# A change to a kernel

A Trainium2 kernel in raw Bass. Each change is traced through the code before it is run; then its result is given, and at the end why.

## The inputs

From the reference program:

~~~python
D_MODEL = 2048
BATCH = 1
SEQ = 256
DEPTH = 1
GRID_W = 64
CTX_LEN = 256
Q_BLOCK = 128
HEAD_DIM = 128
BRANCH_W = 512
N_BRANCHES = 4
MIX_W = N_BRANCHES * BRANCH_W
A_HEADS = 4
A_KV_HEADS = 2
B_HEADS = 4
NA_KH = 8
NA_KW = 16
C_HEADS = 4
C_KV_HEADS = 2
WINDOW = 128
D_HEADS = 4
MLA_KV_RANK = 512
MLA_NOPE = 128
MLA_ROPE = 64
MLA_V = 128
MLA_QK = MLA_NOPE + MLA_ROPE
ROPE_THETA = 10000.0
EPS = 1e-6
IN_SPLITS = (
    A_HEADS * HEAD_DIM, A_KV_HEADS * HEAD_DIM, A_KV_HEADS * HEAD_DIM, BRANCH_W,
    B_HEADS * HEAD_DIM, B_HEADS * HEAD_DIM, B_HEADS * HEAD_DIM, BRANCH_W,
    C_HEADS * HEAD_DIM, C_KV_HEADS * HEAD_DIM, C_KV_HEADS * HEAD_DIM, BRANCH_W,
    D_HEADS * MLA_QK, MLA_KV_RANK, MLA_ROPE, BRANCH_W,
)
IN_COLS = sum(IN_SPLITS)
PLE_DIM = 256
SSM_HEAD_DIM = 64
SSM_INNER = D_MODEL
SSM_HEADS = SSM_INNER // SSM_HEAD_DIM
SSM_GROUPS = 4
SSM_STATE = 128
SSM_CONV = 4
SSM_CHUNK = 128
SSM_HPG = SSM_HEADS // SSM_GROUPS
ATT_HEAD_DIM = 64
FFN_CONV = 3
def setup_inputs(seed=0):
    out = dict(first_inputs(seed))
    for name, value in second_inputs(seed + 1).items():
        if name != "x":
            out[name + "_2"] = value
    return out
def setup_inputs(seed=0):
    import zlib
    import numpy as np
    out = dict(_drawn_inputs(seed))
    spreads = {}
    factors = {'ctx': 3.539,
     'norm_g': 8.0,
     'b_ada': 8.0,
     'a_q_g': 8.0,
     'a_k_g': 8.0,
     'b_q_g': 8.0,
     'b_k_g': 8.0,
     'b_rpb': 8.0,
     'c_q_g': 8.0,
     'c_k_g': 8.0,
     'c_sink': 8.0,
     'd_q_g': 8.0,
     'd_k_g': 8.0,
     'd_kv_g': 8.0,
     'd_w_uk': 6.962,
     'attn_norm_g_2': 3.142,
     'conv_b_2': 28.072,
     'd_skip_2': 200.0,
     'ssm_norm_g_2': 37.776,
     'q_norm_g_2': 67.683,
     'k_norm_g_2': 8.0,
     'sinks_2': 200.0,
     'ffn_norm_g_2': 13.317,
     'ffn_conv_b_2': 13.267,
     'ple_norm_g_2': 200.0,
     'ple_post_g_2': 200.0}
    for name, (base, spread) in spreads.items():
        noise = np.random.default_rng([zlib.crc32(name.encode()), seed]).standard_normal(out[name].shape)
        drawn = base * np.exp(spread * noise) if base else spread * noise
        out[name] = __import__('jax').numpy.asarray(drawn.astype(out[name].dtype))
    for name, factor in factors.items():
        out[name] = (out[name] * factor).astype(out[name].dtype)
    return out
~~~

## The kernel

This version passes the check below. Parts that the changes do not touch are left out, as marked.

~~~python
from contextlib import ExitStack
import numpy as np
import concourse.bass as bass
from concourse import mybir
F32 = mybir.dt.float32
FR = mybir.dt.float32r
I32 = mybir.dt.int32
ALU = mybir.AluOpType
ACT = mybir.ActivationFunctionType
AX = mybir.AxisListType.X
P = 128
D = 2048
NT = 2
KD = D // P
# ... lines 15 to 19 left out
RING = 4
ADA_RING = 11
W = 512
A0, B0, C0, D0 = 0, 1536, 3584, 5120
CKV, DROPE, DG = 5888, 6400, 6464
JOBS1 = [(512, 512, 4, 0), (0, 512, 2, None), (1024, 512, 2, None),
# ... lines 26 to 29 left out
JOBS2 = ([(5152, 512, "T"), (5120, 32, "N")] + [(c, 512, "T") for c in range(5664, 8224, 512)]
# ... lines 31 to 77 left out
def build(nc, a, out):
    ctx = ExitStack()
    with ctx:
        BASE = 16512
        def at(name, off, shape, dt=F32):
            return nc.alloc_sbuf_tensor_at(name, list(shape), dt, offset=BASE + 4 * off)
        def sem(name):
            return ctx.enter_context(nc.semaphore(name))
# ... lines 86 to 93 stand in the diff
        SEL = at("sel", 52440, [P, 2])
        ST = at("st", 52576, [P, 632])
# ... lines 96 to 98 left out
        ADA = [at(f"ada_ring{i}", o, [P, 1024]) for i, o in enumerate(
            (24576, 25600, 26624, 37888, 38912, 39936, 40960, 41984, 49984, 48448, 47104))]
        GW = [at(f"gate_w{i}", o, [P, 1024]) for i, o in enumerate((40960, 47936))]
        GACC = [at(f"gate_acc{i}", o, [P, W]) for i, o in enumerate((41984, 48960, 22528, 25152))]
# ... lines 103 to 107 left out
        PX = at("px", 35840, [P, NT, IN1])
        PC = at("pc", 20480, [P, NT, PCW])
# ... lines 110 to 130 left out
        H = at("h", 43008, [P, NT, D])
        GATE = at("gate", 47104, [P, D])
# ... lines 133 to 139 stand in the diff
        CV = at("conv_tmp", 37888, [P, 2, 4, 256])
        CVE = at("conv_tanh", 39936, [P, 2, 4, 256])
# ... lines 142 to 149 left out
        MR = [at(f"m_ring{i}", o, [P, 4, P]) for i, o in enumerate((51032, 51544, 8192))]
        RR = [at(f"r_ring{i}", o, [P, 4, P]) for i, o in enumerate((47104, 47616, 43008, 43520))]
# ... lines 152 to 154 left out
        KC2 = at("const2", 50000, [P, 5 * P])
        FRQ = at("freq", 50640, [P, 8])
# ... lines 157 to 169 stand in the diff
        UX = at("up_x", 51032, [P, 4, 256])
        FC = at("ffn_cols", 50176, [P, 352])
        FROW = at("ffn_rows", 50528, [P, 3, P])
        PIN = at("p_in", 47104, [P, NT, 256])
        PXH, PXL = at("p_hi", 49152, [P, 512], FR), at("p_lo", 49664, [P, 512], FR)
# ... lines 175 to 177 left out
        bank = [ctx.enter_context(nc.psum_tensor(f"bank{i}", [P, 512], F32)) for i in range(8)]
# ... lines 179 to 196 left out
        w_in = [sem(f"w_loaded{i}") for i in range(RING)]
        hi_ready = sem("hi_ready")
        lo_ready = sem("lo_ready")
        tile_used = sem("tile_used")
# ... lines 201 to 246 left out
        g_ready, e_ready, ff_ready, ff_hi, ff_lo = (sem("ffn_g"), sem("ffn_exp"), sem("ffn_product"),
# ... lines 248 to 261 left out
        N_IN1, J_IN1 = 0, 8
        N_KV, J_KV = N_IN1 + 15 * 8, J_IN1 + 15
        N_O1, J_O1 = N_KV + 4, J_KV + 2
        N_IN2, J_IN2 = N_O1 + 32, J_O1 + 4
        N_O2, J_O2 = N_IN2 + 16 * 8 + 1, J_IN2 + 17
        N_PP, J_PP = N_O2 + 64, J_O2 + 4
        N_UP, J_UP = N_PP + 4, J_PP + 4
        N_DN, J_DN = N_UP + 22 * 8, J_UP + 22
        N_PG, J_PG = N_DN + 4 * 22, J_DN + 4
        N_END = N_PG + 32
        R_X, R_KV, R_O1, R_IN2, R_O2, R_PP, R_UP, R_PG = 0, 16, 20, 28, 36, 52, 53, 61
        TILES, LAST = [], {}
        def banks_of(j):
            return bank[0:4] if j % 2 == 0 else bank[4:8]
# ... lines 276 to 283 left out
        def kv_banks(j):
            return banks_of(j + 1)
# ... lines 286 to 298 left out
        PP_BANKS = ((0, 1), (2, 3), (0, 1), (7, 4))
        def round_bank(r):
            if r < R_O1:
                return bank[6 + r % 2]
            if R_O1 <= r < R_IN2 or R_O2 <= r < R_PP:
                return bank[(2, 4, 5)[r - R_O2] if 0 <= r - R_O2 < 3 else (2, 6, 7, 3)[r % 4]]
            return bank[((4, 5, 6, 7) if R_UP <= r < R_PG else (2, 3, 6, 7))[r % 4]]
# ... lines 306 to 325 left out
        IN1_T, KV_T, O1_T, IN2_T, O2_T, DN_T, PP_T, PG_T = (tiles_of(x) for x in
                                                            ("in1", "kv", "o1", "in2", "o2", "dn", "pp", "pg"))
        for n, (jj, g) in enumerate(IN1_ORDER):
# ... lines 329 to 331 left out
        for first, jobs in ((N_KV, KV_T), (N_O1, O1_T),
                            (N_IN2, IN2_T), (N_O2, O2_T), (N_PP, PP_T), (N_UP, [[(0, 0, 2, 0, W)] * 8] * 22),
                            (N_DN, DN_T), (N_PG, PG_T)):
# ... lines 335 to 421 left out
        def norm_rounds(gain, base=0):
# ... lines 423 to 425 left out
        def row_rounds(src, gain, base):
            return [([src[:, t, (2 * r + i) * P:(2 * r + i + 1) * P] for i in range(2) for t in range(NT)],
                     [(256 * i, 256 * i + 256, COLS[:, gain + 2 * r + i:gain + 2 * r + i + 1], None) for i in range(2)]
                     if gain is not None else [(0, 512, None, None)], base + 512 * r)
                    for r in range(src.shape[2] // 256)]
        ROUNDS = {
            R_X: [([H0N[:, t, k * P:(k + 1) * P] for t in range(NT)] + [CX[:, t, k * P:(k + 1) * P] for t in range(NT)],
                   [(256 * w, 256 * w + 256, SB[:, k, w:w + 1], BB[:, k, w:w + 1]) for w in range(2)], 512 * k)
                  for k in range(KD)],
            R_KV: [([PX[:, t, CKV + k * P:CKV + (k + 1) * P] for t in range(NT)]
# ... lines 436 to 447 stand in the diff
                if not first:
                    sp.wait_ge(lo_ready, n - (RING - 1))
                sp.dma_start(dst, src).then_inc(w_in[slot], 16)
            def load_tile(n, tile):
                w, r0, k, c, width = tile
                load(n, raw[:, n % RING, 0:k * width].rearrange("p (k n) -> p k n", k=k),
                     w[r0:r0 + k * P, c:c + width].rearrange("(k p) n -> p k n", p=P), n % RING, n < RING)
            def load_wide(n, k, slot, w, r0, col):
                load(n, raw[:, slot, :].rearrange("p (k n) -> p k n", k=2),
                     w[r0:r0 + 256, bass.ds(col, W)].rearrange("(k p) n -> p k n", p=P), slot)
            for n in range(N_ADA):
                slot = n % ADA_RING
# ... lines 460 to 463 left out
                sp.dma_start(ADA[slot][:, :].rearrange("p (k n) -> p k n", k=2),
                             ada_tile(n).rearrange("(k p) n -> p k n", p=P)).then_inc(ada_in[slot], 16)
# ... lines 466 to 474 left out
            for n in range(6, N_KV):
                jj, g = IN1_ORDER[n]
# ... lines 477 to 496 left out
            for j in range(4):
                sp.wait_ge(evac, J_PG + j + 1)
                sp.dma_start(out[0, :, j * W:(j + 1) * W].rearrange("(t p) n -> p t n", p=P),
                             H[:, :, j * W:(j + 1) * W]).then_inc(s_out, 16)
            sp.wait_ge(s_out, 64)
        @block.gpsimd
        def _(g):
# ... lines 504 to 568 left out
            g.wait_ge(tile_used, N_KV)
# ... lines 570 to 578 left out
            g.dma_start(H[:, :, :], a["x"][0].rearrange("(t p) n -> p t n", p=P)).then_inc(s_h, 16)
# ... lines 580 to 586 left out
            g.wait_ge(evac, J_IN2)
            g.dma_start(h_dram, H[:, :, :]).then_inc(s_hs, 16)
# ... lines 589 to 594 left out
            g.dma_start(H[:, :, :], h_dram).then_inc(s_h, 16)
# ... lines 596 to 605 left out
            g.wait_ge(tile_used, N_PG)
# ... lines 607 to 613 left out
        def _(act):
            own = Chain(act, a_own)
            def hi(n, slot, size, count):
                act.wait_ge(w_in[slot], count)
                if not (isinstance(n, int) and n < RING):
                    act.wait_ge(tile_used, n - (RING - 1))
                nc.scalar.activation(whi[:, slot, 0:size], raw[:, slot, 0:size], ACT.Copy).then_inc(hi_ready, 1)
# ... lines 621 to 623 left out
            def copy(dst, src):
                return nc.scalar.activation(dst, src, ACT.Copy)
            def phase(first, end, copy_out, later=None, moving=None, begin=None):
                for n in range(begin or first + 2, end + 2):
# ... lines 628 to 630 left out
                    if n - 2 in LAST:
                        act.wait_ge(tile_used, n - 1)
# ... lines 633 to 639 left out
            def one_round(first, k):
                r, (_, pieces, place) = first + k, ROUNDS[first][k]
                act.wait_ge(tr, r + 1)
                if pieces[0][3] is not None and r % 2 == 1:
                    if r >= 2:
                        act.wait_ge(xl_ready, r - 1)
                    for c0, c1, scale, shift in pieces:
                        ins = nc.scalar.activation(TMP[:, 1, c0:c1], round_bank(r)[:, c0:c1], ACT.Identity, scale=scale,
                                                   bias=shift)
                    own(ins)
# ... lines 650 to 656 stand in the diff
                        ins = nc.scalar.activation(dst, src, ACT.Copy, scale=scale)
                    else:
                        ins = nc.scalar.activation(dst, src, ACT.Identity, scale=scale, bias=shift)
                ins.then_inc(xh_ready, 1)
            def job_squares(first, junk):
                def f(j, back):
                    k = j - first
                    if back != (4 if k < 3 else 3):
                        return
                    act.wait_ge(evac, j + 1)
                    for t in range(NT):
                        ins = nc.scalar.activation(junk[:, 0:W], H[:, t, k * W:(k + 1) * W], ACT.Square,
                                                   accum_out=ST[:, 112 + 4 * t + k:113 + 4 * t + k])
                        if t == 0 or k < 3:
                            own(ins)
                    if k == 3:
                        ins.then_inc(sums, 1)
                return f
            def groups(first, todo, b0=6):
                for k, (src, dst) in enumerate(todo, first):
# ... lines 677 to 681 left out
                    copy(dst, b).then_inc(ht_copied, 1)
# ... lines 683 to 693 left out
            def copy_pt(u, buf):
# ... lines 695 to 697 left out
                copy(buf[:, u % 2, :], bank[2 + u % 2][:, :]).then_inc(pt_copied, 1)
# ... lines 699 to 719 left out
            for n in range(N_ADA):
                if n % 8 == 7:
# ... lines 722 to 725 left out
                    copy(MOD[:, j % 4, :], bank[4][:, :]).then_inc(evac, 1)
# ... lines 727 to 740 left out
            def out_in1(j):
                c, w, nt, pc = JOBS1[j - J_IN1]
# ... lines 743 to 748 left out
                for tt in range(nt):
                    dst = PX[:, tt, c:c + w] if tt < NT else PC[:, tt - NT, pc:pc + w]
# ... lines 751 to 795 left out
            act.wait_ge(tile_used, N_O1)
            out_kv(J_KV + 1)
            attend1(8, 32, True)
            def gate_rows(j):
                if j == J_O1:
                    for k in range(4):
                        act.wait_ge(s_gp, k + 1)
                        copy(GATE[:, k * W:(k + 1) * W], bank[(2, 3, 6, 7)[k]][:, :]).then_inc(s_gt, 1)
# ... lines 804 to 808 left out
            def out_in2(j):
# ... lines 810 to 813 left out
                if kind == "N":
                    copy(DTF[0:32, :], b[0][0:32, 0:256]).then_inc(dt_rows, 1)
# ... lines 816 to 821 left out
                for t in range(NT):
                    if c < 2048:
                        dst = Z[:, t, c:c + w]
                    elif c < 7200:
                        dst = Q2[:, t, c - 5152:c - 5152 + w]
                    else:
                        dst = KV2[:, t, c - 7200:c - 7200 + w]
                    ins = nc.scalar.activation(dst, b[t][:, 0:w], ACT.Copy, scale=ST[:, 40 + t:41 + t])
                ins.then_inc(evac, 1)
            def later_in2(j, back):
# ... lines 832 to 838 left out
                if j == J_IN2 and back == 4:
                    act.wait_ge(rb_ps, 1)
                    copy(RB[:, :], bank[2][:, 0:256]).then_inc(rb_ready, 1)
# ... lines 842 to 880 left out
            def states_step(i):
# ... lines 882 to 889 left out
                if i in (22, 23):
                    for k in (2 * i - 44, 2 * i - 43):
                        act.wait_ge(st_ps, k + 1)
                        copy(PREV[:, k * W:(k + 1) * W], bank[(2, 3, 6, 7)[k]][:, :]).then_inc(st_ready, 1)
# ... lines 894 to 900 left out
            def qk_copy(k):
                act.wait_ge(ht, HT_Q + k + 1)
                b = bank[4 + k % 2][:, :].rearrange("p (a c) -> p a c", a=2)
                if k < 8:
                    copy(Q_GROUPS[k][1], b).then_inc(ht_copied, 1)
                else:
                    g = k - 8
                    copy(KT2[:, 2 * g:2 * g + 2, :], b).then_inc(ht_copied, 1)
# ... lines 909 to 924 left out
            for b in range(16):
# ... lines 926 to 939 left out
                if b == 11:
                    act.wait_ge(z_done, 4)
                    copy(IDR[:, :], ID[:, :])
                    copy(MKR[:, 0:256], KC2[:, 0:256]).then_inc(s_mr, 1)
# ... lines 944 to 949 left out
            for u in range(32, 56):
                if u + 1 < 56:
                    prob2(u + 1)
                if u not in PT_BY_DVE:
                    copy_pt(u, PT2)
# ... lines 955 to 961 stand in the diff
                b, c = PP_BANKS[j - J_PP], (j - J_PP) * W
                act.wait_ge(tile_used, N_PP + j - J_PP + 1)
                for t in range(NT):
                    ins = copy(PE_[:, t, c:c + W], bank[b[t]][:, :])
# ... lines 966 to 972 stand in the diff
            out_pp(J_PP + 1)
            split(N_UP + 1)
            one_round(R_UP, 0)
            one_round(R_UP, 1)
            out_pp(J_PP + 2)
            out_pp(J_PP + 3)
            GB, UB = banks_of(J_UP), banks_of(J_UP + 1)
            def low_half(b4, used):
                act.wait_ge(tile_used, used)
# ... lines 982 to 984 left out
            for n in range(N_UP + 2, N_UP + 16):
# ... lines 986 to 990 left out
                if n == N_UP + 15:
                    act.wait_ge(g_ready, 1)
                    nc.scalar.activation(EG[:, :, :], AG[:, :, :], ACT.Tanh, scale=0.5).then_inc(e_ready, 1)
            with act.Fori(0, 10) as i:
                for k in range(16):
                    n = N_UP + 16 + k
                    hi(i * 16 + n, n % RING, 1024, i * 64 + 16 * (n // RING + 1))
                    if k == 1:
                        act.wait_ge(g_ready, i + 1)
# ... lines 1000 to 1006 stand in the diff
                    if k == 15:
                        act.wait_ge(g_ready, i + 2)
                        act.wait_ge(ff_lo, i + 1)
                        nc.scalar.activation(EG[:, :, :], AG[:, :, :], ACT.Tanh, scale=0.5).then_inc(e_ready, 1)
            for n in range(N_DN, N_DN + 9):
                split(n)
# ... lines 1013 to 1019 stand in the diff
                    if back in (5, 7):
                        one_round(R_PG, 2 * (j - J_DN) + (back - 5) // 2)
            phase(N_DN + 2, N_PG, lambda j: None, later_dn, begin=N_DN + 9)
            job_squares(J_DN, JUNK3)(J_DN + 3, 3)
            for n in range(N_PG + 2, N_PG + 5):
                split(n)
            one_round(R_PG, 6)
            one_round(R_PG, 7)
# ... lines 1028 to 1044 left out
        def _(dve):
            own = Chain(dve, v_own)
            tt_, ts_, stt = nc.vector.tensor_tensor, nc.vector.tensor_scalar, nc.vector.scalar_tensor_tensor
            def lo(n, slot, size):
                dve.wait_ge(hi_ready, n + 1)
                tt_(wlo[:, slot, 0:size], raw[:, slot, 0:size], whi[:, slot, 0:size].bitcast(F32),
                    ALU.subtract).then_inc(lo_ready, 1)
# ... lines 1052 to 1054 left out
            def phase(first, end, copy_out=None, later=None, moving=None, begin=None):
                for n in range(begin or first + 2, end + 2):
# ... lines 1057 to 1063 left out
                    if copy_out and n - 2 in LAST:
                        dve.wait_ge(tile_used, n - 1)
# ... lines 1066 to 1072 left out
            def one_round(first, k):
                r, (_, pieces, place) = first + k, ROUNDS[first][k]
                dve.wait_ge(xh_ready, r + 1)
                if pieces[0][3] is not None and r % 2 == 0:
                    if r >= 2:
                        dve.wait_ge(xl_ready, r - 1)
                    for c0, c1, scale, shift in pieces:
                        ins = ts_(TMP[:, r % 2, c0:c1], round_bank(r)[:, c0:c1], scale, shift, ALU.mult, ALU.add)
                    own(ins)
                if pieces[0][3] is not None:
# ... lines 1083 to 1091 stand in the diff
                    else:
                        ins = stt(lo_, src, scale, hi_, ALU.mult, ALU.subtract)
# ... lines 1094 to 1216 left out
            def negmax(u, nh, width, scale, masked, nsink):
# ... lines 1218 to 1227 left out
                tt_(MX[:, u % 4, 0:nh], NM[:, u % 4, 0:nh], nsink, ALU.subtract).then_inc(nm_ready, 1)
# ... lines 1229 to 1286 left out
            def later_in1(j, back):
                jj = j - J_IN1
# ... lines 1289 to 1341 left out
            c, w, nt, pc = JOBS1[J_KV - 1 - J_IN1]
            dve.wait_ge(tile_used, N_KV)
            dve.wait_ge(evac, J_KV - 1)
            for tt in range(nt):
                dst = PX[:, tt, c:c + w] if tt < NT else PC[:, tt - NT, pc:pc + w]
# ... lines 1347 to 1375 left out
            dve.wait_ge(tile_used, N_O1)
# ... lines 1377 to 1399 left out
            def dt_part(back):
                if back == 3:
                    dve.wait_ge(s_t5, 9 * 16)
                    dve.wait_ge(evac, J_IN2 + 2)
# ... lines 1404 to 1517 left out
            def states_step(i):
                if i == 3:
                    dve.wait_ge(s_cs, 1)
                    own(nc.vector.tensor_copy(CS, bank[2][:, 0:96]))
                    tt_(DL, CS[:, 64:96], CS[:, 0:32], ALU.subtract).then_inc(s_dt_v, 1)
# ... lines 1523 to 1606 left out
                def f(j):
                    c = (j - first) * W
                    for t in range(NT):
                        h = H[:, t, c:c + W]
                        ins = tt_(h, banks_of(j)[t][:, :], h, ALU.add)
                    ins.then_inc(evac, 1)
# ... lines 1613 to 1651 left out
            def after_up(pair, part):
# ... lines 1653 to 1656 left out
                if part == 4:
                    dve.wait_ge(e_ready, pair + 1)
                    own(stt(EG[:, :, :], EG[:, :, :], 1.0, AG[:, :, :], ALU.add, ALU.mult))
                if part == 5:
                    stt(EG[:, :, :], EG[:, :, :], 0.5, AU[:, :, :], ALU.mult, ALU.mult).then_inc(ff_ready, 1)
# ... lines 1662 to 1669 stand in the diff
                    return
                conv3(AG, pair * 4, part)
# ... lines 1672 to 1674 left out
            GB, UB = banks_of(J_UP), banks_of(J_UP + 1)
# ... lines 1676 to 1682 left out
            with dve.Fori(0, 10) as i:
                own.loop(i, 15)
                for k in range(16):
                    n = N_UP + 16 + k
                    lo(i * 16 + n, n % RING, 1024)
# ... lines 1688 to 1694 stand in the diff
            split(N_DN)
            split(N_DN + 1)
            after_up(10, -1)
            for part in range(6):
# ... lines 1699 to 1705 stand in the diff
            phase(N_DN + 2, N_PG, add_h(J_DN), later_dn, begin=N_DN + 9)
            for n in range(N_PG + 2, N_PG + 5):
                split(n)
            one_round(R_PG, 6)
            one_round(R_PG, 7)
            def out_pg(j):
                c = (j - J_PG) * W
                if j == J_PG:
# ... lines 1714 to 1719 left out
                dve.wait_ge(se_exp, 10 + j - J_PG)
                own(stt(SG[:, :, :], SG[:, :, :], 1.0, PE_[:, :, c:c + W], ALU.add, ALU.mult))
                stt(H[:, :, c:c + W], SG[:, :, :], 0.5, H[:, :, c:c + W], ALU.mult, ALU.add).then_inc(evac, 1)
            phase(N_PG, N_END, out_pg, begin=N_PG + 5)
        @block.tensor
        def _(pe):
            mm = nc.tensor.matmul
# ... lines 1727 to 1760 stand in the diff
                for r in ((0, 1, 2) if k == 0 else (k + 2,)):
                    if first in (R_O1, R_O2) and r < 3:
                        continue
                    if first == R_O1 and r == 6:
                        pe.wait_ge(o_done, 32)
                    if first == R_O2 and r == 5:
                        pe.wait_ge(o_done, 56)
                    if r < len(ROUNDS[first]):
                        one_round(first, r, normalized)
                if k < len(ROUNDS[first]):
# ... lines 1771 to 1777 stand in the diff
                    if j >= 2:
                        pe.wait_ge(evac, j - 1)
                    last = sum(t[2] for t in job) - 1
                    k0 = 0
                    for t in job:
                        if moving is not None:
                            met_rounds(moving, n - first, normalized)
                        if n == N_IN2 + 3:
                            pe.wait_ge(evac, J_IN2)
                            one_round(R_IN2, 6)
                            one_round(R_IN2, 7)
                        if N_IN2 <= n < N_IN2 + 8:
                            pe.wait_ge(xl_ready, R_IN2 + n - N_IN2 + 1)
                        if n == N_PG + 3:
                            pe.wait_ge(evac, J_PG)
                            one_round(R_PG, 6)
                            one_round(R_PG, 7)
                        if N_PG <= n < N_PG + 8:
                            pe.wait_ge(xl_ready, R_PG + n - N_PG + 1)
                        if n in IN2_ROUND:
                            if IN2_ROUND[n] == 0:
                                pe.wait_ge(s_gt, 4)
                            pe.wait_ge(evac, J_O1 + 1 + IN2_ROUND[n] // 2)
                            one_round(R_IN2, IN2_ROUND[n])
                        if NZ <= n < N_O2:
                            states_step(n - NZ)
                        if n == 8 * 13:
                            pe.wait_ge(s_gcols, 1)
# ... lines 1806 to 1817 stand in the diff
                            pe.wait_ge(s_ones, 1)
                            pe.wait_ge(gw_used, 32)
                            for k in range(KD):
                                ins = mm(bank[7][:, 2 * k:2 * k + 2], GACC[k // 4][:, (k % 4) * P:(k % 4 + 1) * P], ONES,
                                         start=True, stop=True)
                            ins.then_inc(s_gc, 1)
                        if n == N_O1 + 8:
                            for k in range(KD):
# ... lines 1826 to 1829 left out
                        if n in PG_ROUND:
                            pe.wait_ge(evac, J_DN + 1 + PG_ROUND[n] // 2)
# ... lines 1832 to 1850 left out
            def one_round(first, k, normalized=None):
# ... lines 1852 to 1856 left out
                if normalized is not None and (r - first) % 2 == 0:
                    pe.wait_ge(xn_ready, normalized + (r - first) // 2 + 1)
# ... lines 1859 to 1886 left out
            def mod_columns(i):
                pe.wait_ge(evac, 2 * i + 2)
                for k in range(4 * i, 4 * i + 4):
                    for w in range(2):
                        ins = mm(bank[5][:, 256 + 32 * w + 2 * k:258 + 32 * w + 2 * k], MOD[:, (2 * i + 1 - w) % 4,
                                 (k % 4) * P:(k % 4 + 1) * P], SEL[:, 0:2], start=True, stop=True)
                ins.then_inc(s_modc, 1)
# ... lines 1894 to 1900 stand in the diff
                if n % 8 == 0 and j >= 1:
                    pe.wait_ge(evac, j)
                pe.wait_ge(ada_in[slot], 16 * (n // ADA_RING + 1))
                for c in range(2):
                    k = 2 * (n % 8) + c
                    q = 32 * (k % 4)
                    ins = mm(bank[4][q:q + 32, :], CT32[:, k, :], ADA[slot][:, c * W:(c + 1) * W],
                             start=k < 4, stop=k >= KD - 4)
# ... lines 1909 to 1930 left out
            in1_tile(7)
            pe.wait_ge(evac, J_IN1)
# ... lines 1933 to 1939 stand in the diff
                    pe.wait_ge(ex_done, u - 1)
                if u in GROUPS_BY:
                    pe.wait_ge(ht_copied, GROUPS_BY[u])
                j = h * KVH[m] // 4
                ins = mm(bank[u % 2][:, :], QTS[m][:, h, t * P:(t + 1) * P], key_cols(m, j), start=True,
                         stop=m != "D")
                if m == "D":
                    ins = mm(bank[u % 2][:, :], QTRD[0:64, h, t * P:(t + 1) * P], KTR[0:64, j, :], start=False,
# ... lines 1948 to 1958 left out
            def attend1(first, end, begun=False):
# ... lines 1960 to 1965 left out
                for u in range(first, end):
# ... lines 1967 to 1969 left out
                    if u == 9:
                        pe.wait_ge(s_uv, 1)
                        pe.wait_ge(evac, J_O1)
# ... lines 1973 to 1992 left out
            pe.wait_ge(xl_ready, R_O1)
            for n in range(N_KV, N_O1):
# ... lines 1995 to 1997 left out
                if n == N_KV + 3:
                    pe.wait_ge(hd_ready, 2)
# ... lines 2000 to 2015 stand in the diff
                if b in SEG_BY_ACT:
                    pe.wait_ge(seg_in_a, by_act)
# ... lines 2018 to 2021 left out
                mm(bank[b % 4][:, :], SLT, RR[b % 4][:, :, :].rearrange("p h l -> p (h l)"), start=True,
# ... lines 2023 to 2040 left out
            def states_step(i):
                if i == 1:
                    pe.wait_ge(s_dt_v, 2)
                    pe.wait_ge(evac, J_IN2 + 12)
                    for t in range(NT):
                        mm(bank[2][:, 32 * t:32 * t + 32], TRI, ADT[:, t, :], start=True, stop=True)
                    mm(bank[2][:, 64:96], ONE, ADT[:, 0, :], start=True, stop=True).then_inc(s_cs, 1)
                if i == 4:
                    pe.wait_ge(evac, J_IN2 + 13)
# ... lines 2050 to 2062 left out
                if i in (21, 24):
                    for k in range(4):
# ... lines 2065 to 2071 left out
                        else:
                            if k == 0:
                                pe.wait_ge(st_ready, 4)
                            mm(bank[(2, 3, 6, 7)[k]][:, :], XBB[:, 4 + k, P:2 * P], PREV[:, k * W:(k + 1) * W],
                               start=True, stop=True).then_inc(yo_ps, 1)
                if i == 31:
                    pe.wait_ge(yo_done, 4)
# ... lines 2079 to 2085 stand in the diff
                pe.wait_ge(m_ready, b + 1)
                if b % 2 == 0 and b >= 4:
                    pe.wait_ge(y_out, b // 2 - 1)
                for i in range(4):
                    c = 64 * ((h0 + i) % 8)
                    ins = mm(bank[6 + (b // 2) % 2][:, c:c + 64], m_ring(b)[:, i, :],
# ... lines 2092 to 2098 left out
                if 4 <= b < 10:
                    for k in (2 * b - 8, 2 * b - 7):
                        if k == 0:
                            pe.wait_ge(evac, J_O2)
# ... lines 2103 to 2127 left out
            for u in range(32, 56):
# ... lines 2129 to 2133 left out
                if u == 55:
                    pe.wait_ge(y_scaled, 8)
# ... lines 2136 to 2142 stand in the diff
            ins.then_inc(s_fct, 1)
            def project_p(k):
# ... lines 2145 to 2152 stand in the diff
                project_p(k)
            one_round(R_UP, 0, 2)
            one_round(R_UP, 1, 2)
            pe.wait_ge(s_fcc, 1)
            project_p(3)
            def up_job(j, n, counted):
                pe.wait_ge(evac, counted(j - 1, 2))
                for g in range(8):
                    if j == J_UP:
                        if g == 1:
                            pe.wait_ge(evac, J_UP)
                        if 1 <= g <= 3:
                            one_round(R_UP, 2 * g, 2)
# ... lines 2166 to 2180 stand in the diff
    nc = bacc.Bacc("TRN2", target_bir_lowering=False, num_devices=1)
    shapes = {"w_ada": (D, 3 * D), "w_in": (D, IN1), "w_out": (D, D), "d_w_uk": (512, 512), "d_w_uv": (512, 512),
# ... lines 2183 to 2199 left out
~~~

## The check

Each version is built for the chip and then run in the instruction-level simulator with its race detector on. The run must end, and the outputs must be finite and agree with the reference within bounds. A version can fail by a data race, a semaphore race, a deadlock, NaN or inf, wrong values, a read of memory that it has not written, or a refusal by the build. The simulator fills memory that was never written with NaN and refuses most reads of bytes that still belong to an earlier tile.

## Change 1, to the kernel above

~~~diff
--- before.py
+++ after.py
@@ -86,8 +86,12 @@
         raw = at("raw", 0, [P, RING, 1024])
         whi = at("whi", 4096, [P, RING, 1024], FR)
         wlo = at("wlo", 8192, [P, RING, 1024], FR)
-        XHL = at("xhl", 12288, [P, 2, 15360], FR)
-        XH, XL = XHL[:, 0, :], XHL[:, 1, :]
+        XH, XL = at("xhl_high", 12288, [P, 8192], FR), at("xhl_low", 27648, [P, 8192], FR)
+        XP_IN2 = at("xhl_pairs_in2", 16384, [P, KD, 2, 256], FR)
+        XP_UP = at("xhl_pairs_up", 12288, [P, KD, 2, 256], FR)
+        XH_O2, XL_O2 = at("xhl_high_o2", 12288, [P, 8192], FR), at("xhl_low_o2", 20480, [P, 8192], FR)
+        XH_DN, XL_DN = at("xhl_high_dn", 20480, [P, 11264], FR), at("xhl_low_dn", 31744, [P, 11264], FR)
+        XH_PG, XL_PG = at("xhl_high_pg", 12288, [P, 4096], FR), at("xhl_low_pg", 16384, [P, 4096], FR)
         TMP = at("tmp", 51032, [P, 2, 512])
         ID = at("ident", 52056, [P, P])
         COLS = at("cols", 52184, [P, 256])
@@ -133,7 +137,7 @@
         XN = at("xn", 20480, [P, NT, D])
         JUNK = at("junk", 24576, [P, D])
         Z = at("z", 12288, [P, NT, D])
-        Q2 = at("q2", 20480, [P, NT, D])
+        Q2 = at("q2", 31744, [P, NT, D])
         KV2 = at("kv2", 24576, [P, NT, 1024])
         XBX, XBB = at("xbc_x", 27648, [P, 16, 256]), at("xbc_bc", 35840, [P, 8, 256])
         RB = at("root_rows", 47360, [P, 256])
@@ -157,13 +161,13 @@
         XDEC = at("x_dec", 39936, [P, D])
         PREV = at("prev_t", 29696, [P, D])
         QT2 = at("qt2", 16384, [P, 16, 256])
-        KT2 = at("kt2", 31744, [P, 8, 256])
+        KT2 = at("kt2", 22528, [P, 8, 256])
         PR2 = at("probs2", 35840, [P, 2, 512])
         PT2 = at("probs_t2", 36864, [P, 2, 512])
         IDR = at("ident_r", 41984, [P, P], FR)
         MKR = at("swa_mask_r", 42112, [P, 256], FR)
         KDUP = [at(f"k_dup{t}", o, [P, 8, P]) for t, o in enumerate((4096, 7168))]
-        JUNK3 = at("junk3", 48128, [P, W])
+        JUNK2, JUNK3 = at("junk2", 28672, [P, W]), at("junk3", 48128, [P, W])
         AG = at("acc_g", 47104, [P, 4, 256])
         AU = at("acc_u", 48128, [P, 4, 256])
         EG = at("tanh_g", 49152, [P, 4, 256])
@@ -436,12 +440,19 @@
                     + [PC[:, t, 2048 + k * P:2048 + (k + 1) * P] for t in range(NT)],
                     [(0, 512, COLS[:, 104 + k:105 + k], None)], 512 * k) for k in range(4)],
             R_O1: row_rounds(O1, None, 0),
-            R_IN2: row_rounds(H, 16, 4096),
+            R_IN2: row_rounds(H, 16, 0),
             R_O2: row_rounds(Y, 64, 0) + row_rounds(Q2, None, 4096),
             R_UP: norm_rounds(32),
             R_PG: row_rounds(H, 48, 0),
             R_PP: row_rounds(PIN, None, 0),
         }
+        def halves(first, lo, hi):
+            if first in (R_IN2, R_UP):
+                pairs = XP_IN2 if first == R_IN2 else XP_UP
+                k, c = lo // 256, lo % 256
+                return pairs[:, k, 0, c:c + hi - lo], pairs[:, k, 1, c:c + hi - lo]
+            xh, xl = {R_O2: (XH_O2, XL_O2), R_PP: (PXH, PXL), R_PG: (XH_PG, XL_PG)}.get(first, (XH, XL))
+            return xh[:, lo:hi], xl[:, lo:hi]
         @block.sync
         def _(sp):
             def load(n, dst, src, slot, first=False):
@@ -650,7 +661,7 @@
                     copy(XH[:, place:place + 512], TMP[:, 1, :]).then_inc(xh_ready, 1)
                     return
                 for c0, c1, scale, shift in pieces:
-                    dst, src = (PXH if first == R_PP else XH)[:, place + c0:place + c1], round_bank(r)[:, c0:c1]
+                    dst, src = halves(first, place + c0, place + c1)[0], round_bank(r)[:, c0:c1]
                     if scale is None:
                         ins = copy(dst, src)
                     elif shift is None:
@@ -955,7 +966,7 @@
                 if u < 36:
                     y_square(u - 28)
             def later_o2(j, back):
-                job_squares(J_O2, JUNK)(j, back)
+                job_squares(J_O2, JUNK2)(j, back)
                 if j == J_O2 and back == 5:
                     one_round(R_PP, 0)
             def out_pp(j):
@@ -966,7 +977,7 @@
                 ins.then_inc(evac, 1)
             phase(N_O2, N_PP, lambda j: None, later_o2, R_O2)
             split(N_PP + 2)
-            job_squares(J_O2, JUNK)(J_O2 + 3, 3)
+            job_squares(J_O2, JUNK2)(J_O2 + 3, 3)
             split(N_PP + 3)
             out_pp(J_PP)
             split(N_UP)
@@ -1000,7 +1011,7 @@
                         low_half(UB, i * 16 + (N_UP + 16))
                     if k == 8:
                         act.wait_ge(ff_ready, i + 1)
-                        copy(XH[:, bass.ds(i * 1024 + 4096, 1024)].rearrange("p (c t) -> p c t", c=4),
+                        copy(XH_DN[:, bass.ds(i * 1024, 1024)].rearrange("p (c t) -> p c t", c=4),
                              EG[:, :, :]).then_inc(ff_hi, 1)
                     if k == 9:
                         low_half(GB, i * 16 + (N_UP + 24))
@@ -1013,7 +1024,7 @@
                 if n == N_DN + 1:
                     low_half(UB, N_DN)
             act.wait_ge(ff_ready, 11)
-            copy(XH[:, 14336:15360].rearrange("p (c t) -> p c t", c=4), EG[:, :, :]).then_inc(ff_hi, 1)
+            copy(XH_DN[:, 10240:11264].rearrange("p (c t) -> p c t", c=4), EG[:, :, :]).then_inc(ff_hi, 1)
             def later_dn(j, back):
                 if j < J_DN + 3:
                     job_squares(J_DN, JUNK3)(j, back)
@@ -1083,9 +1094,9 @@
                     tt_(XL[:, place:place + 512], TMP[:, r % 2, :], XH[:, place:place + 512].bitcast(F32),
                         ALU.subtract).then_inc(xl_ready, 1)
                     return
-                xh, xl = (PXH, PXL) if first == R_PP else (XH, XL)
                 for c0, c1, scale, _ in pieces:
-                    lo_, hi_ = xl[:, place + c0:place + c1], xh[:, place + c0:place + c1].bitcast(F32)
+                    hi_, lo_ = halves(first, place + c0, place + c1)
+                    hi_ = hi_.bitcast(F32)
                     src = round_bank(r)[:, c0:c1]
                     if scale is None:
                         ins = tt_(lo_, src, hi_, ALU.subtract)
@@ -1662,8 +1673,8 @@
             def low_product(pair, place):
                 dve.wait_ge(ff_hi, pair + 1)
                 sl = bass.ds(place, 1024) if not isinstance(place, int) else slice(place, place + 1024)
-                tt_(XL[:, sl].rearrange("p (c t) -> p c t", c=4), EG[:, :, :],
-                    XH[:, sl].bitcast(F32).rearrange("p (c t) -> p c t", c=4), ALU.subtract).then_inc(ff_lo, 1)
+                tt_(XL_DN[:, sl].rearrange("p (c t) -> p c t", c=4), EG[:, :, :],
+                    XH_DN[:, sl].bitcast(F32).rearrange("p (c t) -> p c t", c=4), ALU.subtract).then_inc(ff_lo, 1)
             def after_gate(pair, part):
                 if part == -1:
                     whole(GB, 6 + 2 * pair + 1)
@@ -1688,7 +1699,7 @@
                     if 1 <= k <= 7:
                         after_up(i, k - 2)
                     if k == 8:
-                        low_product(i, i * 1024 + 4096)
+                        low_product(i, i * 1024)
                     if 9 <= k <= 13:
                         after_gate(i + 1, k - 10)
             own.leave(10)
@@ -1699,7 +1710,7 @@
                 split(N_DN + 2 + part)
                 after_up(10, part)
             split(N_DN + 8)
-            low_product(10, 14336)
+            low_product(10, 10240)
             def later_dn(j, back):
                 if j < J_DN + 3 and back in (5, 7):
                     one_round(R_PG, 2 * (j - J_DN) + (back - 5) // 2)
@@ -1727,34 +1738,41 @@
             def tile(n, slot, body):
                 pe.wait_ge(lo_ready, n + 1)
                 body().then_inc(tile_used, 1)
-            def token_major(b4, nt, t, k0, last, stride, base, width, slot, xh=XH, xl=XL, c0=0):
+            def columns(xh, xl, stride):
+                def f(k, tt):
+                    o = k * stride + tt * P
+                    return xh[:, o:o + P], xl[:, o:o + P]
+                return f
+            X_IN1, X_O1, X_O2 = columns(XH, XL, 512), columns(XH, XL, 256), columns(XH_O2, XL_O2, 256)
+            X_PP, X_DN, X_PG = columns(PXH, PXL, 256), columns(XH_DN, XL_DN, 256), columns(XH_PG, XL_PG, 256)
+            def X_IN2(k, tt):
+                return XP_IN2[:, k, 0, tt * P:(tt + 1) * P], XP_IN2[:, k, 1, tt * P:(tt + 1) * P]
+            def token_major(b4, nt, t, k0, last, x, width, slot, c0=0):
                 for c in range(c0, t):
                     k = k0 + c
                     wh = whi[:, slot, c * width:(c + 1) * width]
                     wl = wlo[:, slot, c * width:(c + 1) * width]
                     for tt in range(nt):
-                        o = base + k * stride + tt * P
-                        for i, (x, w) in enumerate(((xl, wh), (xh, wh), (xh, wl))):
-                            ins = mm(b4[tt][:, 0:width], x[:, o:o + P], w, start=k == 0 and i == 0,
-                                     stop=k == last and i == 2)
+                        xh, xl = x(k, tt)
+                        for i, (s, w) in enumerate(((xl, wh), (xh, wh), (xh, wl))):
+                            ins = mm(b4[tt][:, 0:width], s, w, start=k == 0 and i == 0, stop=k == last and i == 2)
                 return ins
-            def feature_major(b4, t, k0, last, slot, base=0):
+            def feature_major(b4, t, k0, last, slot, pairs):
                 for c in range(t):
                     k = k0 + c
                     for f in range(4):
                         o = c * W + f * P
-                        mm(b4[f][:, :].rearrange("p (s n) -> p s n", s=2), whi[:, slot, o:o + P],
-                           XHL[:, :, base + k * 256:base + (k + 1) * 256], start=k == 0, stop=False)
+                        mm(b4[f][:, :], whi[:, slot, o:o + P], pairs[:, k, :, :].rearrange("p s n -> p (s n)"),
+                           start=k == 0, stop=False)
                     for f in range(4):
                         o = c * W + f * P
-                        ins = mm(b4[f][:, 256:512], wlo[:, slot, o:o + P],
-                                 XH[:, base + k * 256:base + (k + 1) * 256], start=False, stop=k == last)
+                        ins = mm(b4[f][:, 256:512], wlo[:, slot, o:o + P], pairs[:, k, 0, :], start=False,
+                                 stop=k == last)
                 return ins
-            def narrow(b, slot, base):
+            def narrow(b, slot, pairs):
                 for k in range(KD):
-                    for i, (w, x) in enumerate(((whi, XL), (whi, XH), (wlo, XH))):
-                        ins = mm(b[0:32, 0:256], w[:, slot, 32 * k:32 * k + 32],
-                                 x[:, base + k * 256:base + (k + 1) * 256],
+                    for i, (w, s) in enumerate(((whi, 1), (whi, 0), (wlo, 0))):
+                        ins = mm(b[0:32, 0:256], w[:, slot, 32 * k:32 * k + 32], pairs[:, k, s, :],
                                  start=k == 0 and i == 0, stop=k == KD - 1 and i == 2)
                 return ins
             def met_rounds(first, k, normalized):
@@ -1771,7 +1789,7 @@
                     pe.wait_ge(xl_ready, first + k + 1)
             PG_ROUND = {N_DN + 22 * (k // 2 + 1) + 3 + 2 * (k % 2): k for k in range(6)}
             IN2_ROUND = {N_O1 + 8 * (k // 2 + 1) + 3 + 2 * (k % 2): k for k in range(6)}
-            def jobs(first, j0, tiles, stride, base=0, kinds=None, nts=None, moving=None, normalized=None):
+            def jobs(first, j0, tiles, x, kinds=None, nts=None, moving=None, normalized=None):
                 n = first
                 for jj, job in enumerate(tiles):
                     j = j0 + jj
@@ -1806,12 +1824,12 @@
                         if j == J_DN and k0 == 40:
                             pe.wait_ge(ff_lo, 11)
                         if kinds and kinds[jj] == "N":
-                            tile(n, n % RING, lambda: narrow(banks_of(j)[0], n % RING, base))
+                            tile(n, n % RING, lambda: narrow(banks_of(j)[0], n % RING, XP_IN2))
                         elif kinds and kinds[jj] == "F":
-                            tile(n, n % RING, lambda: feature_major(banks_of(j), t[2], k0, last, n % RING, base))
+                            tile(n, n % RING, lambda: feature_major(banks_of(j), t[2], k0, last, n % RING, XP_IN2))
                         else:
                             tile(n, n % RING, lambda: token_major(banks_of(j), nts[jj] if nts else NT, t[2], k0, last,
-                                                                  stride, base, t[4], n % RING))
+                                                                  x, t[4], n % RING))
                         k0 += t[2]
                         n += 1
                         if n == 8 * 9 + 2:
@@ -1894,7 +1912,7 @@
             def in1_tile(n):
                 jj, g = IN1_ORDER[n]
                 pe.wait_ge(xl_ready, R_X + 2 * g + 2)
-                tile(n, n % RING, lambda: token_major(banks_of(J_IN1 + jj), JOBS1[jj][2], 2, 2 * g, KD - 1, 512, 0, 512,
+                tile(n, n % RING, lambda: token_major(banks_of(J_IN1 + jj), JOBS1[jj][2], 2, 2 * g, KD - 1, X_IN1, 512,
                                                       n % RING))
             for n in range(N_ADA):
                 j, slot = n // 8, n % ADA_RING
@@ -1933,7 +1951,7 @@
             pe.wait_ge(s_bb, 4)
             for n in range(8, 16):
                 in1_tile(n)
-            jobs(16, J_IN1 + 2, IN1_T[2:], 512, 0, nts=[j[2] for j in JOBS1[2:]])
+            jobs(16, J_IN1 + 2, IN1_T[2:], X_IN1, nts=[j[2] for j in JOBS1[2:]])
             def scores1(u):
                 m, h, t = UNITS1[u]
                 if u >= 2:
@@ -2000,16 +2018,16 @@
                     pe.wait_ge(evac, J_KV + 1)
                     groups(4, GROUPS1[4:10], 2)
                 if n < N_KV + 3:
-                    tile(n, n % RING, lambda: token_major(kv_banks(j), 4, 2, 2 * g, 3, 512, 0, 512, n % RING))
+                    tile(n, n % RING, lambda: token_major(kv_banks(j), 4, 2, 2 * g, 3, X_IN1, 512, n % RING))
                     continue
                 pe.wait_ge(lo_ready, n + 1)
-                token_major(kv_banks(j), 4, 1, 2 * g, 3, 512, 0, 512, n % RING)
+                token_major(kv_banks(j), 4, 1, 2 * g, 3, X_IN1, 512, n % RING)
                 scores1(8)
                 scores1(9)
-                token_major(kv_banks(j), 4, 2, 2 * g, 3, 512, 0, 512, n % RING, c0=1).then_inc(tile_used, 1)
+                token_major(kv_banks(j), 4, 2, 2 * g, 3, X_IN1, 512, n % RING, c0=1).then_inc(tile_used, 1)
             attend1(8, 32, True)
             pe.wait_ge(o_done, 31)
-            jobs(N_O1, J_O1, O1_T, 256, moving=R_O1)
+            jobs(N_O1, J_O1, O1_T, X_O1, moving=R_O1)
             TRI, SLT, ONE = KC2[:, 256:384], KC2[:, 384:512], KC2[:, 512:640]
             def seg(b):
                 by_act = sum(a <= b for a in SEG_BY_ACT)
@@ -2079,7 +2097,7 @@
                     pe.wait_ge(evac, J_O2 - 1)
                     for b in range(4):
                         seg(b)
-            jobs(N_IN2, J_IN2, IN2_T, 256, 4096, kinds=[j[2] for j in JOBS2])
+            jobs(N_IN2, J_IN2, IN2_T, X_IN2, kinds=[j[2] for j in JOBS2])
             pe.wait_ge(xd_ready, 2)
             for b in range(16):
                 t, h0 = b // 8, 4 * (b % 8)
@@ -2136,7 +2154,7 @@
                     for k in range(3):
                         one_round(R_O2, k)
             values2(55)
-            jobs(N_O2, J_O2, O2_T, 256, moving=R_O2)
+            jobs(N_O2, J_O2, O2_T, X_O2, moving=R_O2)
             pe.wait_ge(s_fc, 64)
             for k, n in enumerate((128, 128, 96)):
                 ins = nc.tensor.transpose(bank[7][:, k * P:k * P + n], FROW[0:n, k, :], ID[0:n, 0:n])
@@ -2145,8 +2163,7 @@
                 n = N_PP + k
                 if k == 2:
                     pe.wait_ge(evac, J_PP + 1)
-                tile(n, n % RING, lambda: token_major([bank[i] for i in PP_BANKS[k]], NT, 2, 0, 1, 256, 0, W, n % RING,
-                                                      PXH, PXL))
+                tile(n, n % RING, lambda: token_major([bank[i] for i in PP_BANKS[k]], NT, 2, 0, 1, X_PP, W, n % RING))
             pe.wait_ge(xl_ready, R_PP + 1)
             pe.wait_ge(evac, J_PP - 1)
             for k in range(3):
@@ -2166,15 +2183,15 @@
                             one_round(R_UP, 2 * g + 1, 2)
                         pe.wait_ge(xl_ready, R_UP + g + 1)
                     tile(counted(n + g, 16), (n + g) % RING,
-                         lambda: feature_major(banks_of(j), 2, 2 * g, KD - 1, (n + g) % RING))
+                         lambda: feature_major(banks_of(j), 2, 2 * g, KD - 1, (n + g) % RING, XP_UP))
             for half in range(2):
                 up_job(J_UP + half, N_UP + 8 * half, lambda x, per: x)
             with pe.Fori(0, 10) as i:
                 for half in range(2):
                     up_job(J_UP + 2 + half, N_UP + 16 + 8 * half, lambda x, per: i * per + x)
             pe.wait_ge(ff_lo, 10)
-            jobs(N_DN, J_DN, DN_T, 256, 4096)
-            jobs(N_PG, J_PG, PG_T, 256)
+            jobs(N_DN, J_DN, DN_T, X_DN)
+            jobs(N_PG, J_PG, PG_T, X_PG)
 def kernel(**inputs):
     import concourse.bacc as bacc
     from concourse.bass_utils import run_bass_kernel_spmd
~~~

### Trace

1. The diff in order, with word offsets above `BASE`.
 - `XHL` (12288–43008) is split. XH is 12288–20480, XL 27648–35840, XP_IN2 16384–24576 and XP_UP 12288–20480. XH_O2 is 12288–20480, XL_O2 20480–28672, XH_DN 20480–31744, XL_DN 31744–43008, XH_PG 12288–16384 and XL_PG 16384–20480.
 - Q2 moves from 20480 to 31744–35840, and KT2 from 31744 to 22528–24576. JUNK2 is new at 28672–29184.
 - R_IN2 base goes from 4096 to 0; `halves` picks destinations.
 - ACT and DVE `one_round` use `halves`; the O2 squares use JUNK2.
 - The product copies and `low_product` go to XH_DN/XL_DN, places 4096 lower.
 - PE: `columns`, `X_*`, `token_major`, `feature_major`, `narrow` and all callers. No semaphore, bank or wait changes.

2. `halves` for paired rounds. `row_rounds` gives pieces (0,256) and (256,512) at place 512*r. Round 0 gives k=0 and k=1 with c=0; round 3 gives lo=1536, k=6 and lo=1792, k=7; round 7 gives k=14, 15. KD=16 fits. Could a 512-wide piece cross a pair? That arises only for `gain is None`, and R_IN2 passes 16. The body of `norm_rounds` is left out; it takes the gain 32, and its only printed contract is that same piece form. Nothing printed gives a wider piece.

3. `feature_major` operands. The old moving operand was [P, 2, 256] with a long step, and the output viewed as s=2. The new one is `pairs[:, k, :, :]` flattened: 512 contiguous FR words, high first. Output columns 0–255 get the high product and 256–511 the low, as before. The third product still adds `wlo` times high to 256–511. N=512 is one bank, the limit that the Trainium skill's PSUM page states. `start=k == 0` covers the whole bank first, so the flags are unchanged.

4. `narrow` order: old (whi,XL),(whi,XH),(wlo,XH); new (whi,1),(whi,0),(wlo,0) with s=1 low. These agree. `token_major`: old offset `base + k*stride + tt*P`; of the operands made by `columns`, X_IN1 uses 512, the others 256. The DN base 4096 became 0 with products moved alike. Last DN k is 43: 43*256+128+128=11264, exactly the width. X_O2 last k is 31, ending at 8192. X_PG last k is 15, ending at 4096. X_PP ends at 512. X_IN1 last is 15*512+512=8192. All sizes fit.

5. DVE unpacking: `hi_, lo_ = halves(...)`, then `hi_.bitcast(F32)`. ACT takes `[0]`, the high part. Both map the same (first, place), so the subtraction reads what ACT wrote, ordered by `xh_ready`. R_X and R_KV fall to (XH, XL); R_X's early-return branch still names XH and XL. R_O1 also lands there.

6. O1 to IN2. O1 operands sit at 12288–16384 and 27648–31744. IN2 rounds are written during O1: round 0 at 16384–17408, round 4 at 20480–21504, round 7 at 23552–24576. Is 20480–24576 still PC, needed by attention? PC is `at("pc", 20480...)`. Round 4 is issued after `pe.wait_ge(evac, J_O1 + 1 + IN2_ROUND[n] // 2)`, that is J_O1+3, and after `attend1(8, 32, True)`. The PE page of the Trainium skill says MATMULs complete in program order, so PE reads of PC have ended. GACC[2] at 22528 is read by PE at n=74, inside IN1. JUNK begins at 24576, where XP_IN2 ends.

7. IN2 outputs. The second half of XP_IN2, 20480–24576, is where Q2 used to be written during IN2; Q2 now goes to 31744–35840. That range was XL's IN2 half in the old map, live through IN2, so nothing else could occupy it then. Z at 12288–16384 is below XP_IN2; KV2 at 24576–26624 touches its end without overlap. XBX ends at 31744 and XBB begins at 35840, so Q2 fits exactly between them.

8. After IN2, could a buffer that used the freed XL range collide with Q2 at 31744–35840? The printed one is KT2, moved to 22528. Others printed nearby are PREV 29696–31744, PR2 35840 and XDEC 39936; none overlap. Definitions at lines 142–149 and 152–154 are left out, so 33792–35840 cannot be fully verified.

9. KT2 at 22528–24576 is written by `qk_copy` after `act.wait_ge(ht, HT_Q + k + 1)`. Those transposes are issued in the b loop, `4 <= b < 10`, after `jobs(N_IN2...)`. PE order means every XP_IN2 read at those bytes is over. QT2 at 16384–20480 is closed by the same wait.

10. O2 rounds. Rounds 0–2 run inside u=55, before `values2(55)`. They write XL_O2 at 20480–22016, below KT2, so no live reader is met. Round 3 ends at 22528. Round 4 starts on KT2, but it is issued in `jobs(N_O2...)`, after the last scores and `values2(55)`. Rounds 8–11 cross KV2, read by PE before then. Rounds 14–15 take 27648–28672, which old rounds 0–1 took even earlier. Q2 is a source for rounds 8–15 and lies at 31744, clear of XH_O2 and XL_O2.

11. Squares and XN. JUNK at 24576 would have struck XL_O2; JUNK2 starts at 28672, just past its end. First use waits `evac, j + 1` with j=J_O2. XN 20480–24576 now overlaps XL_O2, live until the last O2 tile. Normalizing needs the sums of all four jobs; the last `job_squares` waits `evac` J_O2+4, which the DVE add gives after `tile_used` for that job. The reads precede XN.

12. UP. XP_UP rounds 0 and 1 write 12288–14336 after the O2 tiles; round 7 ends at 20480, where XN begins. Does XH_DN at 20480 overwrite XN early? The first copy waits `ff_ready, 1`, which needs `g_ready` and gate banks from J_UP complete; XN's last transposes are in J_UP at g=3. XH_DN pair 10 ends at 31744, XL_DN starts there, and neither meets XP_UP, which PE reads through the Fori.

13. Loop places: i=0 gives 0, i=9 gives 9216–10240, the tail 10240–11264. High and low use the same place. R_PG rounds run in DN and write 12288–20480, where XP_UP is dead and DN reads nothing.

14. PE_'s address is left out. It must miss 16384–20480 while XP_UP and XL_PG are live; the old map made 16384–20480 and 31744–43008 the candidates. Nothing printed puts it in the former.

15. Weighing: widths, orders and lifetimes agree at every printed place. The riskiest new access is XL_O2 over KT2 and KV2, closed by the program order of rounds 3 onward after `values2(55)`. The residual doubt is left-out buffers. The forecast is a pass.

Verdict before the run: it passes the check (chance of passing: 80 in 100).

### Result

The version passed the check. It also gave the right result on a Trainium2 chip.

## Why change 1 passed

A near version read memory that it had not written, or went out of bounds:

~~~text
RuntimeError: Attempt to read data for sbuf tensor xhl_low_o2_57 (id: 14) accessed memory that's potentially conflicting with
  - junk_117 (line 83, 
~~~

From that version to this one:

~~~diff
--- before.py
+++ after.py
@@ -168,5 +168,5 @@
         MKR = at("swa_mask_r", 42112, [P, 256], FR)
         KDUP = [at(f"k_dup{t}", o, [P, 8, P]) for t, o in enumerate((4096, 7168))]
-        JUNK3 = at("junk3", 48128, [P, W])
+        JUNK2, JUNK3 = at("junk2", 28672, [P, W]), at("junk3", 48128, [P, W])
         AG = at("acc_g", 47104, [P, 4, 256])
         AU = at("acc_u", 48128, [P, 4, 256])
@@ -967,5 +967,5 @@
                     y_square(u - 28)
             def later_o2(j, back):
-                job_squares(J_O2, JUNK)(j, back)
+                job_squares(J_O2, JUNK2)(j, back)
                 if j == J_O2 and back == 5:
                     one_round(R_PP, 0)
@@ -978,5 +978,5 @@
             phase(N_O2, N_PP, lambda j: None, later_o2, R_O2)
             split(N_PP + 2)
-            job_squares(J_O2, JUNK)(J_O2 + 3, 3)
+            job_squares(J_O2, JUNK2)(J_O2 + 3, 3)
             split(N_PP + 3)
             out_pp(J_PP)
~~~

The place most easily broken is the new `XL_O2`, words 20480 to 28672. ACT's squares of the O2 jobs write a scratch row while later O2 jobs still read `XL_O2` through `X_O2`. `JUNK` is `at("junk", 24576, [P, D])`; its first `W` words, 24576 to 25088, are `XL_O2` columns 4096 to 4608, the low half for k = 16 and 17. `later_o2` squares job `J_O2` after `act.wait_ge(evac, j + 1)`, when the next jobs still need those columns.

The line that keeps it right is `JUNK2, JUNK3 = at("junk2", 28672, [P, W]), ...`: 28672 is exactly where `XL_O2` ends, and both `job_squares` calls of O2 now name `JUNK2`.

The near version differs only there and in those two calls. Its message names a read of `xhl_low_o2` that conflicts with `junk`, which fits `job_squares(J_O2, JUNK)`; that the reader is an O2 matmul is likely, since the message does not print the instruction. In the kernel before the change the O2 operands' low half began at 27648, above the squares' 24576 to 25088.

The rule comes from the code's offsets and the message: a scratch range may not overlap an operand still to be read.

The trace in hindsight. Step 11 decided it: "JUNK at 24576 would have struck XL_O2; JUNK2 starts at 28672, just past its end."

Step 10 holds in "Rounds 14–15 take 27648–28672, which old rounds 0–1 took even earlier": at 512 words a round from 20480, round 14 starts at 27648 and round 15 at 28160, and old XL began at 27648 with 512 words a round. Step 6 is false in placing round 7 among the IN2 rounds "written during O1": `IN2_ROUND` holds rounds 0 to 5 only, and rounds 6 and 7 are issued at `n == N_IN2 + 3`. Step 13's "R_PG rounds run in DN" is false in the same way: `PG_ROUND` holds rounds 0 to 5, and rounds 6 and 7 are issued at `n == N_PG + 3`. Neither slip changes the ranges that the rounds write.

Steps 2, 8, 10 and 14 lean partly on left-out lines: the body of `norm_rounds`, definitions near Q2, the readers of KV2 and the address of `PE_`. The pass in the simulator and the right result on the chip show no harm from them.

To carry over. When an operand region is split and moved at fixed offsets, check every scratch output written during that operand's life, even one whose values nobody reads, against the new range.
